# A change to a kernel

A Trainium2 kernel in raw Bass. Each change is traced through the code before it is run; then its result is given, and at the end why.

## The inputs

From the reference program:

~~~python
D_MODEL = 1024
BATCH = 1
SEQ = 256
DEPTH = 1
POOL_WINDOWS = (2, 4, 8, 16)
POOL_GROUPS = len(POOL_WINDOWS)
POOL_WIDTH = D_MODEL // 2
POOL_GROUP_DIM = POOL_WIDTH // POOL_GROUPS
ATTN_HEADS = 8
HEAD_DIM = 64
ATTN_WIDTH = ATTN_HEADS * HEAD_DIM
MOBA_BLOCK = 256
MOBA_TOPK = 3
MOBA_Q_CHUNK = 64
ROPE_THETA = 500000.0
ROT_DIM = HEAD_DIM // 4
N_BRANCHES = 2
IN_PROJ_WIDTH = POOL_WIDTH + 3 * ATTN_WIDTH + N_BRANCHES * D_MODEL
PEER_HEADS = 8
PEER_NKEYS = 128
PEER_EXPERTS = PEER_NKEYS * PEER_NKEYS
PEER_QDIM = 256
PEER_HALF = PEER_QDIM // 2
PEER_TOPK = 16
PEER_TOKEN_CHUNK = 128
EPS = 1e-6
NEG = -1e30
CHUNK = 64
N_HEADS_A = 8
N_HEADS_B = 8
D_A = N_HEADS_A * HEAD_DIM
D_B = N_HEADS_B * HEAD_DIM
D_MIX = D_A + D_B
N_LEFT_CHUNKS = 8
BAND_CHUNKS = N_LEFT_CHUNKS + 1
REL_CLIP = 128
Q_BLOCK = 128
D_FF = 2816
CONV_WIDTH = 3
LN_EPS = 1e-5
DEEPNORM_ALPHA = (2.0 * DEPTH) ** 0.25
DEEPNORM_BETA = (8.0 * DEPTH) ** -0.25
PROJ_COLS = 3 * D_A + N_HEADS_A + 3 * D_B
def setup_inputs(seed=0):
    out = dict(first_inputs(seed))
    for name, value in second_inputs(seed + 1).items():
        if name != "x":
            out[name + "_2"] = value
    return out
def setup_inputs(seed=0):
    import zlib
    import numpy as np
    out = dict(_drawn_inputs(seed))
    spreads = {}
    factors = {'b_ada': 4.549,
     'norm_mix_g': 8.0,
     'pool_scale': 3.049,
     'norm_ffn_g': 18.483,
     'norm_final_g': 2.731,
     'b_forget_2': 37.784,
     'rel_bias_2': 3.541,
     'ln1_b_2': 2.828,
     'conv_b_2': 6.493,
     'ln2_b_2': 2.839}
    for name, (base, spread) in spreads.items():
        noise = np.random.default_rng([zlib.crc32(name.encode()), seed]).standard_normal(out[name].shape)
        drawn = base * np.exp(spread * noise) if base else spread * noise
        out[name] = __import__('jax').numpy.asarray(drawn.astype(out[name].dtype))
    for name, factor in factors.items():
        out[name] = (out[name] * factor).astype(out[name].dtype)
    return out
~~~

## The kernel

This version passes the check below. Parts that the changes do not touch are left out, as marked.

~~~python
from collections import deque
from contextlib import ExitStack
import numpy as np
import concourse.bass as bass
from concourse import mybir
F32 = mybir.dt.float32
F32R = mybir.dt.float32r
U32 = mybir.dt.uint32
ALU = mybir.AluOpType
ACT = mybir.ActivationFunctionType
AX = mybir.AxisListType
P = 128
T = 256
D = 1024
KD = D // P
SLOT = 4096
NSLOT = 6
NW = 4
# ... lines 19 to 33 left out
        at += w
    return out, at
CONST_AT, CONST_N = offsets(CONST)
# ... lines 37 to 46 stand in the diff
    quarters = {"ada": 0, "in": 4, "br": 4, "out": 4, "keys": 0, "q": 0, "in2": 4, "out2": 4, "up": 4, "down": 4}
    return [(kind, i, slot, 2 if (kind, i) == ("down", 5) else quarters[kind])
            for kind, i, slot in chunks], len(first)
CHUNKS, N_FIRST = chunk_table()
USED = ("ada", "in", "br", "out", "keys", "q", "in2", "out2", "up", "down")
QUARTERS = [(kind, i, slot, z) for kind, i, slot, nq in sorted(CHUNKS, key=lambda c: (USED.index(c[0]), c[1])) for z in range(nq)]
QUARTER = {(kind, i, z): q for q, (kind, i, _, z) in enumerate(QUARTERS)}
# ... lines 54 to 65 stand in the diff
    for n in range(256):
        b = LATER_BUFS[n][0] if n in LATER_BUFS else queue.popleft()
        out.append((b, had.get(b)))
        queue.append(b)
        had[b] = n
    return out
ROW_BUFS = row_buffers()
def batch_behind(n):
# ... lines 74 to 84 stand in the diff
QUERY_PIECES, QUERY_PLAN = query_plan()
def route_plan():
    steps, at, credit, exps = [], STEPS_AHEAD, 0.0, {}
    for i, (b0, size) in enumerate(BATCHES):
# ... lines 89 to 105 left out
class Mark:
    def __init__(self, sem, step=1):
        self.sem, self.step, self.n, self.at, self.settled = sem, step, 0, {}, False
    def put(self, name):
        self.n += self.step
        assert self.at.get(name, self.n) == self.n, name
        assert self.settled == (name in self.at), name
        self.at[name] = self.n
        return self.sem, self.step
    def of(self, name):
        return self.at[name] if self.settled else 1
    def settle(self):
        self.n, self.settled = 0, True
# ... lines 119 to 121 left out
    def wait_ge(self, mark, name):
        n = mark.of(name)
        if self.passed.get(mark.sem.name, 0) < n:
            self.passed[mark.sem.name] = n
            self.e.wait_ge(mark.sem, n)
# ... lines 127 to 129 left out
class Banks:
    def __init__(self, where):
        self.free, self.where = [(b, ()) for b in range(8)], where
    def take(self, pe, name):
        b, events = self.free.pop(0)
        self.where[name] = b
# ... lines 136 to 138 left out
    def give(self, name, mark, event, *more):
        self.free.append((self.where[name], ((mark, event), *more)))
def build(nc, x_in, c_in, consts, bands_in, bmask_in, cols, relb, rows, w_ada, w_in, w_pool, w_br, w_out, w_q, keysT, uv, w_in2, w_f2,
          w_out2, w_up, w_down, out):
    with ExitStack() as ctx:
        def sb(name, shape, dt=F32):
            return ctx.enter_context(nc.sbuf_tensor(name, shape, dt))
        def sem(name):
            return ctx.enter_context(nc.semaphore(name))
        with nc.sbuf_tensor("ring_r", [P, NSLOT * SLOT], F32R) as ring_r:
# ... lines 149 to 155 left out
        h_sb = sb("h_sb", [P, KD, T])
# ... lines 157 to 159 left out
        with nc.sbuf_tensor("area_r", [P, 6 * 1024], F32R) as area_r:
# ... lines 161 to 172 left out
        mod = sb("mod", [P, 48])
# ... lines 174 to 176 left out
        ps = [ctx.enter_context(nc.psum_tensor(f"ps{i}", [P, 512], F32)) for i in range(8)]
# ... lines 178 to 185 left out
        ident, ones = K("ident"), K("ones")
        ALL, tile = slice(0, T), [slice(0, P), slice(P, T)]
        slots = [ring[:, i * SLOT:(i + 1) * SLOT] for i in range(NW)] + [util[:, 0:SLOT], util[:, SLOT:2 * SLOT]]
        slots_r = [ring_r[:, i * SLOT:(i + 1) * SLOT] for i in range(NW)] + [util_r[:, 0:SLOT], util_r[:, SLOT:2 * SLOT]]
        sources = {"ada": w_ada, "in": w_in, "br": w_br, "out": w_out, "q": w_q, "in2": w_in2, "out2": w_out2,
                   "up": w_up, "down": w_down}
        def quarter(q):
            kind, i, slot, z = QUARTERS[q]
            if kind in ("br", "out2"):
                def part(v):
                    return v.rearrange("p (k n) -> p k n", k=4)[:, :, z * 256:(z + 1) * 256]
            elif kind == "down":
                def part(v):
                    return v.rearrange("p (k n) -> p k n", k=4)[:, z:z + 1, :]
            else:
                def part(v):
# ... lines 202 to 204 left out
            hi = ring_r[:, a:a + w.shape[1] * w.shape[2]].rearrange("p (k n) -> p k n", k=w.shape[1])
# ... lines 206 to 209 left out
        A3r = area_r[:, :].rearrange("p (g j t) -> p g j t", g=6, j=4)
        A3 = area[:, :].rearrange("p (g j t) -> p g j t", g=6, j=4)
        qT, kT, yT, pT = A3[:, 1], A3[:, 2], A3[:, 4], A3[:, 5]
# ... lines 213 to 245 left out
        gate1 = area[:, 5 * D:6 * D]
# ... lines 247 to 249 left out
        def col(n, tt, what):
            c = 48 + 8 * tt + ("first", "sum", "squares", "part", "root", "rstd", "rstd alpha").index(what)
            return mx[:, c:c + 1]
        fz, fe, fl = small[0:8, 0:256], small[0:8, 256:512], small[0:8, 512:768]
        cum, ncum = stat[0:8, 0:256], stat[0:8, 256:512]
        hid_hi, hid_lo = three(util_r, 0, KF), three(area_r, 0, KF)
        vbuf = prob[:, :, :].rearrange("p a n -> p (a n)")[:, 0:1024].rearrange("p (a j t) -> p a j t", a=2, j=2)
# ... lines 257 to 262 stand in the diff
        stored = Mark(sem("s_stored"), 16)
        high = Mark(sem("s_high"))
        low = Mark(sem("s_low"))
# ... lines 266 to 272 stand in the diff
        def pair(name):
            return bank(name)[:, :].rearrange("p (j t) -> p j t", j=2)
        def unit(kind, i, z):
            return ("quarter", QUARTER[kind, i, z + 1])
# ... lines 277 to 297 left out
        def head_of(att, h):
            if att == 1:
                return qT, kT, vt, yT, h
            return (qa, ka, va, None, h) if h < 8 else (qb, kb, vb, None, h - 8)
        heads = {1: 8, 2: 16}
        cols_of = [slice(0, P), slice(P, 3 * P)]
        beside_high = {i: (16 + 2 * i, 17 + 2 * i) for i in range(4)}
# ... lines 305 to 311 stand in the diff
            sp = Engine(e)
            def load(n):
                kind, i, slot, _ = CHUNKS[n]
                earlier = [c for c in CHUNKS[:n] if c[2] == slot]
                if N_FIRST <= n < N_FIRST + NW:
                    sp.wait_ge(done, ("rows", last_rows[slot]))
                elif (kind, i) == ("q", 3):
                    sp.wait_ge(done, ("mix1", 1, 1))
                elif earlier:
                    sp.wait_ge(*released(*earlier[-1][0:2]))
                src = keysT if kind == "keys" else sources[kind][i]
                e.dma_start(slots[slot][:, 0:src.shape[-1]], src).then_inc(*loaded[slot].put((kind, i)))
            e.dma_start(csig[0:1, :], c_in).then_inc(*once["c"].put(0))
# ... lines 325 to 332 stand in the diff
            e.dma_start(wp, w_pool).then_inc(*once["wp"].put(0))
            for n in range(5, N_FIRST):
                if CHUNKS[n][0:2] == ("ada", 6):
                    sp.wait_ge(made, ("x low", 1, 7))
                    sp.wait_ge(done, ("tokens", 0, 1))
                    e.dma_start(bands, bands_in).then_inc(*once["bands"].put(0))
                load(n)
            sp.wait_ge(done, ("h2t", 1, 4))
            e.dma_start(g_fin[0:1, :], rows[0:1, :]).then_inc(*once["gf"].put(0))
            sp.wait_ge(arrived[255], 255)
            for n in range(N_FIRST, len(CHUNKS)):
                load(n)
                if CHUNKS[n][0:2] == ("in2", 3):
                    e.dma_start(util[:, 0:3072], relb).then_inc(*once["rb"].put(0))
                    e.dma_start(bmask, bmask_in).then_inc(*once["bk"].put(0))
                if CHUNKS[n][0:2] == ("up", 1):
                    sp.wait_ge(done, ("heads", 2, 7))
                    for z, name in enumerate(("g1", "b1")):
                        e.dma_start(ln1[z], rows[1 + z:2 + z, :].broadcast_to([P, D])).then_inc(*once[name].put(0))
                if CHUNKS[n][0:2] == ("up", 4):
                    sp.wait_ge(done, ("mix2", 1, 1))
                    for z, name in enumerate(("g2", "b2")):
                        e.dma_start(ln2[z], rows[3 + z:4 + z, :].broadcast_to([P, D])).then_inc(*once[name].put(0))
            for tt in range(2):
                for half in range(2):
                    sp.wait_ge(made, ("row shift", 5, tt, half))
                    e.dma_start(out[tt * P:(tt + 1) * P, HALF[half]], xt[:, tt, HALF[half]]).then_inc(
                        *stored.put((tt, half)))
            sp.wait_ge(stored, (1, 1))
# ... lines 362 to 379 left out
        def scalar(e):
            act = Engine(e)
            def split_high(*qs):
                for q in qs:
                    kind, i, slot, _ = QUARTERS[q]
                    w, _, hi = quarter(q)
                    act.wait_ge(loaded[slot], (kind, i))
                    if Q2 <= q < Q2 + HI:
                        act.wait_ge(done, ("rows", last_rows[NW + q % HI // 4]))
                    elif q >= HI and QUARTERS[q - HI][0:2] != ("in", 0):
                        act.wait_ge(done, quarter_read(q - HI))
                    e.activation(hi, w, ACT.Copy).then_inc(*high.put(q))
# ... lines 392 to 464 left out
            act.wait_ge(made, ("ada", 6, 3))
# ... lines 466 to 471 left out
            def xy_high(k):
                act.wait_ge(made, ("y", 1, k))
                act.wait_ge(done, ("heads", 1, 7))
                e.activation(A3r[:, 1, k, :], yT[:, k, :], ACT.Copy).then_inc(*acted.put(("xy high", k)))
            for i in range(11):
# ... lines 477 to 484 left out
                if i < 4:
                    act.wait_ge(done, ("window", i))
                    e.activation(pT[:, i, :], bank(("window", i))[:, 0:T], ACT.Copy).then_inc(*acted.put(("window", i)))
                if 1 <= i < 5:
                    g = i - 1
                    act.wait_ge(done, ("mix", g))
                    act.wait_ge(once["cl"], 0)
                    e.activation(pT[:, g, :], bank(("mix", g))[:, 0:T], ACT.Copy, scale=C("pscale")[:, g:g + 1]).then_inc(
                        *acted.put(("mix", g)))
                if i == 5:
                    for k in range(4):
                        act.wait_ge(acted, ("mix", k))
                        act.wait_ge(done, ("mix", 3))
                        e.activation(A3r[:, 0, k, :], pT[:, k, :], ACT.Copy).then_inc(*acted.put(("xp high", k)))
# ... lines 499 to 507 stand in the diff
            for half in range(2):
                act.wait_ge(done, ("gate1", half))
                act.wait_ge(done, ("quarter", 35))
                e.activation(gate1[:, HALF[half]], bank(("gate1", half))[:, :], ACT.Copy).then_inc(
                    *acted.put(("gate1", half)))
# ... lines 513 to 518 left out
            def shifted(tt, k):
                act.wait_ge(done, ("turned x1", tt, k // 4))
                act.wait_ge(made, "aff2")
                c = k % 4 * P
                e.activation(h_sb[:, k, tile[tt]], bank(("turned x1", tt, k // 4))[:, c:c + P], ACT.Identity,
                             bias=mod[:, 24 + k:25 + k], scale=aff[:, 8 + k:9 + k]).then_inc(
                    *acted.put(("shifted", tt, k)))
            def queries(h):
                copy_unit(("q", h), Q3[:, 2 * h:2 * h + 2, :])
# ... lines 528 to 532 left out
            def tile_queries(h, tt):
                act.wait_ge(done, ("q", h, tt))
                e.activation(Q3[:, 2 * h:2 * h + 2, tile[tt]],
                             bank(("q", h, tt))[:, 0:T].rearrange("p (j n) -> p j n", j=2), ACT.Copy).then_inc(
                    *acted.put(("q", h, tt)))
            def tile_scores(h, tt):
                act.wait_ge(done, ("scores", h, tt))
                e.activation(s_all[:, tt, 2 * h:2 * h + 2, :],
                             bank(("scores", h, tt))[:, 0:T].rearrange("p (j n) -> p j n", j=2), ACT.Copy).then_inc(
                    *acted.put(("scores", h, tt)))
            def turned_h2(tt, k0):
                act.wait_ge(done, ("h2t", tt, k0))
                e.activation(h2t[:, tt, k0 * P:(k0 + 4) * P], bank(("h2t", tt, k0))[:, :], ACT.Copy).then_inc(
                    *acted.put(("h2t", tt, k0)))
            def gate2_row(half):
                act.wait_ge(done, ("gate2", half))
                act.wait_ge(done, ("h2t", 1, 4))
                e.activation(gate2[:, HALF[half]], bank(("gate2", half))[:, :], ACT.Copy).then_inc(
                    *acted.put(("gate2", half)))
# ... lines 552 to 555 left out
            def forget_high():
                act.wait_ge(once["wf"], 0)
# ... lines 558 to 565 left out
            for k in range(4):
                shifted(0, k)
            tile_queries(0, 0)
            tile_scores(0, 0)
            turned_h2(0, 0)
            turned_h2(0, 4)
# ... lines 572 to 586 stand in the diff
                             bank(("turned x", n, tt, half))[:, :].rearrange("p (k t) -> p k t", k=4), ACT.Copy).then_inc(
                    *acted.put(("x high", n, tt, half)))
            for i, (b0, size) in enumerate(BATCHES):
                tt, k0 = divmod(b0, 128)
                if b0 == 136:
# ... lines 592 to 600 left out
                act.wait_ge(made, ("dot", b0 + size - 1))
                e.activation(ga, av[:, tt, k0:k0 + size], ACT.Gelu).then_inc(*acted.put(("gelu", b0)))
                for n in range(b0, b0 + size):
                    act.wait_ge(made, ("weight", b0))
                    if n >= 8:
# ... lines 606 to 618 stand in the diff
                    gain_row((b0 - 104) // 4)
                if b0 == 112:
                    forget_high()
# ... lines 622 to 686 left out
            def tap(i, z, dst):
                act.wait_ge(done, unit("up", i, z))
                for jj in range(2):
# ... lines 690 to 692 left out
                    e.activation(dst[:, jj, :], pair(unit("up", i, z))[:, jj, :], ACT.Identity, bias=cb[:, f:f + 1],
                                 scale=cw[:, 3 * f + 2:3 * f + 3]).then_inc(*acted.put(("tap", i, z, jj)))
# ... lines 695 to 715 left out
            act.wait_ge(made, ("hid low", 10))
# ... lines 717 to 719 left out
        def vector(e):
            dve = Engine(e)
            def split_low(*qs):
                for q in qs:
                    w, lo, hi = quarter(q)
                    dve.wait_ge(high, q)
                    e.tensor_tensor(lo, w, hi.bitcast(F32), ALU.subtract).then_inc(*low.put(q))
            def copy_unit(name, dst):
# ... lines 728 to 735 stand in the diff
                                           mod[:, 4 * c + j:4 * c + j + 1]).then_inc(*made.put(("ada", c, j)))
            def x_low(n, src3, hi3, k, span=ALL):
# ... lines 738 to 748 stand in the diff
                for j0 in (0, 2):
                    xs, ss = x3[:, j0:j0 + 2, :], scratch[:, j0:j0 + 2, :]
                    dve.wait_ge(done, ("rope", name, j0))
                    dve.wait_ge(once["ct2"], 0)
                    e.tensor_tensor(ss, pair(("rope", name, j0)), K("sinm").unsqueeze(1).broadcast_to([P, 2, T]),
                                    ALU.mult).then_inc(*made.put(("sin", name, j0)))
                    e.tensor_tensor(xs, xs, K("cosm").unsqueeze(1).broadcast_to([P, 2, T]), ALU.mult).then_inc(
# ... lines 756 to 766 left out
            def masked(att, i):
# ... lines 768 to 771 left out
                dve.wait_ge(once["ct2"], 0)
# ... lines 773 to 778 left out
            def pool_gated(z):
                dve.wait_ge(done, ("quarter", 32 + z))
                dve.wait_ge(acted, ("gate", 0))
                dve.wait_ge(done, unit("in", 7, 2))
                e.tensor_tensor(merged[:, 2 * z:2 * z + 2, :], pair(("quarter", 32 + z)), gates[:, 2 * z:2 * z + 2, :],
                                ALU.mult).then_inc(*made.put(("gated", z)))
# ... lines 785 to 791 left out
            def rows_added(n, tt, halves=range(2)):
                gate, gated = gate1 if n == 2 else gate2, gated_of[n]
# ... lines 794 to 806 left out
            def row_part(n, tt):
                dve.wait_ge(acted, ("row squares", n, tt, 0))
                e.tensor_scalar(col(n, tt, "part"), col(n, tt, "part"), 1.0 / D, K("eps"), ALU.mult, ALU.add).then_inc(
                    *made.put(("row part", n, tt)))
            def row_rstd(n, tt):
                dve.wait_ge(acted, ("root", n, tt))
                e.reciprocal(col(n, tt, "rstd"), col(n, tt, "root")).then_inc(*made.put(("row rstd", n, tt)))
            def row_diagonal(n, tt):
                row_rstd(n, tt)
                dve.wait_ge(made, ("row rstd", n, tt))
# ... lines 817 to 820 left out
                e.tensor_scalar(by_rstd[tt], ident, col(n, tt, "rstd"), None, ALU.mult).then_inc(
# ... lines 822 to 825 left out
            for half in range(2):
                dve.wait_ge(acted, ("csig", half))
                e.tensor_tensor(crow[:, HALF[half]], csig[:, HALF[half]], bank(("c row", half))[:, :], ALU.mult).then_inc(
# ... lines 829 to 831 left out
            def affine1(kh):
                four = slice(4 * kh, 4 * kh + 4)
                both = mod[:, 0:16].rearrange("p (a k) -> p a k", a=2)[:, :, four]
                dve.wait_ge(once["cl"], 0)
                dve.wait_ge(made, ("ada", 2 + kh, 3))
                e.tensor_tensor(both, both, C("b_ada")[:, 0:16].rearrange("p (a k) -> p a k", a=2)[:, :, four],
                                ALU.add).then_inc(*made.put(("mod1", kh)))
                dve.wait_ge(made, ("mod1", kh))
                e.scalar_tensor_tensor(aff[:, four], mod[:, 8 + 4 * kh:12 + 4 * kh], 1.0, C("g_mix")[:, four], ALU.add,
                                       ALU.mult).then_inc(*made.put(("aff1", kh)))
            ada(0)
# ... lines 843 to 862 stand in the diff
            split_low(20, 21)
            ada(7)
            split_low(*range(22, 26))
            for i in range(11):
                if i < 8:
                    masked(1, i)
# ... lines 869 to 892 stand in the diff
                dve.wait_ge(acted, ("gate", 1))
                e.tensor_tensor(g, pair(("quarter", 36 + z)), g, ALU.mult).then_inc(*made.put(("gated", 4 + z)))
                dve.wait_ge(made, ("gated", 4 + z))
                e.tensor_tensor(m, m, g, ALU.add).then_inc(*made.put(("merge", z)))
                dve.wait_ge(acted, ("xm high", z))
                e.tensor_tensor(lo_r[:, 2 * z:2 * z + 2, :], m, xm_hi[:, 2 * z:2 * z + 2, :].bitcast(F32),
                                ALU.subtract).then_inc(*made.put(("xm low", z)))
# ... lines 900 to 902 left out
            def shifted(tt):
                for k in range(4, KD):
                    dve.wait_ge(done, ("turned x1", tt, 1))
                    e.tensor_scalar(h_sb[:, k, tile[tt]], bank(("turned x1", tt, 1))[:, (k - 4) * P:(k - 3) * P],
                                    aff[:, 8 + k:9 + k], mod[:, 24 + k:25 + k], ALU.mult, ALU.add).then_inc(
                        *made.put(("shifted", tt, k)))
# ... lines 909 to 916 left out
            hi = small[:, 336:400].rearrange("p (j n) -> p j n", j=4)
# ... lines 918 to 944 left out
            def route(tt, h0, nh, mem):
# ... lines 946 to 968 left out
                e.tensor_copy(hi[:, 0:nh, :], ch[:, 0:nh, :]).then_inc(*made.put((*key, "hi")))
                dve.wait_ge(made, (*key, "col"))
                e.tensor_copy(lo[:, 0:nh, :], ci[:, 0:nh, :]).then_inc(*made.put((*key, "lo")))
                for z, pos in ((0, hi), (1, lo)):
                    yield
                    dve.wait_ge(made, (*key, "lo") if z == 0 else (*key, "picked", 0))
                    e.tensor_tensor(hot[:, 0:nh], pos[:, 0:nh, :].unsqueeze(3).broadcast_to(four),
                                    K("iota").unsqueeze(1).unsqueeze(1).broadcast_to(four), ALU.is_equal).then_inc(
# ... lines 977 to 991 left out
                e.tensor_tensor(g3, cv[:, 0:nh, :], cv[:, 0:nh, 0:1].broadcast_to([P, nh, 16]), ALU.subtract).then_inc(
# ... lines 993 to 999 left out
                e.tensor_tensor(g3, g3, mx[:, 40:40 + nh].unsqueeze(2).broadcast_to([P, nh, 16]), ALU.mult).then_inc(
                    *made.put(("gw", tt, h0 + nh - 1)))
                yield
            def advance(steps, n):
# ... lines 1004 to 1017 stand in the diff
                e.tensor_tensor(xg[3][:, tt, HALF[half]], xt[:, tt, HALF[half]], g_fin[:, HALF[half]], ALU.mult).then_inc(
                    *made.put(("row gain", 3, tt, half)))
            def x3_again(tt):
                dve.wait_ge(made, ("row rstd alpha", 3, tt))
                e.tensor_scalar(xt[:, tt, :], xg[3][:, tt, :], col(3, tt, "rstd alpha"), None, ALU.mult).then_inc(
                    *made.put(("x3", tt)))
            def turned_low(n, hi3, lo3, tt, half):
                dve.wait_ge(acted, ("x high", n, tt, half))
                e.tensor_tensor(lo3[:, 4 * half:4 * half + 4, tile[tt]],
                                bank(("turned x", n, tt, half))[:, :].rearrange("p (k t) -> p k t", k=4),
                                hi3[:, 4 * half:4 * half + 4, tile[tt]].bitcast(F32), ALU.subtract).then_inc(
                    *made.put(("x low", n, tt, half)))
            for i, (b0, size) in enumerate(BATCHES):
                tt, k0 = divmod(b0, 128)
                if b0 == 124:
                    dve.wait_ge(acted, "wf high")
                    e.tensor_tensor(wf_lo, wf[:, :].rearrange("p (k n) -> p k n", k=KD), wf_hi.bitcast(F32),
                                    ALU.subtract).then_inc(*made.put("wf low"))
# ... lines 1036 to 1197 left out
        def tensor(e):
            pe = Engine(e)
            banks = Banks(where)
            def group(name):
                return ps[banks.take(pe, name)]
            def wait_low(q):
                pe.wait_ge(low, q)
            def passes(q, x):
                _, lo, hi = quarter(q)
# ... lines 1207 to 1275 left out
            def values(att, i):
                _, _, v3, _, h = head_of(att, i)
                if i % 2 == 0:
                    group(("out", att, i // 2))
                r, pt = 64 * (i % 2), probT[:, i % 4, :]
                o = ps[where["out", att, i // 2]][r:r + 64, 0:T]
                pe.wait_ge(acted, ("turned", att, i))
                e.matmul(o, v3[:, 0, h * 64:(h + 1) * 64], pt[:, 0:T], start=True, stop=False)
                e.matmul(o[:, P:T], v3[:, 1, h * 64:(h + 1) * 64], pt[:, T:384], start=False, stop=True).then_inc(
                    *done.put(("pv", att, i)))
                if i % 2:
                    banks.give(("out", att, i // 2), made, ("y", att, i // 2))
            def turned_rows(tt):
                pe.wait_ge(made, ("row diagonal", 1, tt))
# ... lines 1290 to 1298 left out
            def turned_x1(tt):
                pe.wait_ge(made, ("row diagonal", 2, tt))
# ... lines 1301 to 1307 left out
            def spread(name, row, half):
                o = group((name, half))
                e.matmul(o[:, :], ones[0:1, :], row[0:1, HALF[half]], start=True, stop=True).then_inc(
                    *done.put((name, half)))
            pe.wait_ge(once["ct"], 0)
            pe.wait_ge(once["c"], 0)
            for half in range(2):
                spread("c row", csig, half)
                banks.give(("c row", half), made, ("crow", half))
            for tt in range(2):
                turned_rows(tt)
# ... lines 1319 to 1326 stand in the diff
                        ins = e.matmul(mixer[tt][:, :], h_sb[:, k, tile[tt]], w[:, k, :], start=(k == 0), stop=(k == KD - 1))
                    if k0 == 4:
                        ins.then_inc(*done.put(("tokens", 0, tt)))
            for tt in range(2):
                banks.give(("tokens", 0, tt), acted, ("u", tt))
# ... lines 1332 to 1340 left out
            rope("k")
            tokens("in", 3, 2, xs, lambda k: [])
# ... lines 1343 to 1366 stand in the diff
                    values(1, i - 3)
                if i < 4:
                    o = group(("window", i))
                    pe.wait_ge(once["bands"], 0)
# ... lines 1371 to 1375 left out
                if 1 <= i < 5:
                    g = i - 1
                    o = group(("mix", g))
                    pe.wait_ge(once["wp"], 0)
                    pe.wait_ge(acted, ("window", g))
# ... lines 1381 to 1400 stand in the diff
                a = NW * SLOT + (QUARTER["out", half, 0] % HI) * 1024
                wh = ring_r[:, a:a + 4096].rearrange("p (q k n) -> p k q n", q=4, k=KD)
                wl = slots_r[SLOT_OF["out", half]].rearrange("p (k n) -> p k n", k=KD)
                wait_low(QUARTER["out", half, 3])
                for k in range(KD):
                    pe.wait_ge(made, ("xm low", k // 2))
# ... lines 1407 to 1411 left out
            def queries(h, pieces):
                c = h // 2
                w = slots[SLOT_OF["q", c]].rearrange("p (k n) -> p k n", k=KD)
                pe.wait_ge(loaded[SLOT_OF["q", c]], ("q", c))
                for m in pieces:
                    if m == 0:
                        group(("q", h))
                    jj, k = divmod(m, KD)
                    z = 2 * (h % 2) + jj
                    for tt in range(2):
                        pe.wait_ge(made if k >= 4 else acted, ("shifted", tt, k))
# ... lines 1423 to 1427 left out
            def tile_queries(h, tt):
                w = slots[SLOT_OF["q", 0]].rearrange("p (k n) -> p k n", k=KD)
                o = group(("q", h, tt))
                pe.wait_ge(loaded[SLOT_OF["q", 0]], ("q", 0))
                for k in range(KD):
                    pe.wait_ge(made if k >= 4 else acted, ("shifted", tt, k))
                    for jj in range(2):
                        z = 2 * h + jj
                        ins = e.matmul(o[:, jj * P:(jj + 1) * P], w[:, k, z * P:(z + 1) * P], h_sb[:, k, tile[tt]],
                                       start=(k == 0 and jj == 0), stop=(k == KD - 1 and jj == 1))
                ins.then_inc(*done.put(("q", h, tt)))
                banks.give(("q", h, tt), acted, ("q", h, tt))
            def tile_scores(h, tt):
                o = group(("scores", h, tt))
                pe.wait_ge(loaded[SLOT_OF["keys", 0]], ("keys", 0))
                pe.wait_ge(acted, ("q", h, tt))
                for z in range(2):
                    ins = e.matmul(o[:, z * P:(z + 1) * P], Q3[:, 2 * h + z, tile[tt]], keys3[:, 2 * h + z, :], start=True,
                                   stop=True)
                ins.then_inc(*done.put(("scores", h, tt)))
                banks.give(("scores", h, tt), acted, ("scores", h, tt))
# ... lines 1449 to 1458 left out
            def turned_h2(tt, k0):
                o = group(("h2t", tt, k0))
                pe.wait_ge(made, ("shifted", tt, 7))
                pe.wait_ge(acted, ("shifted", tt, 3))
                for k in range(4):
                    ins = e.transpose(o[:, k * P:(k + 1) * P], h_sb[:, k0 + k, tile[tt]], ident)
                ins.then_inc(*done.put(("h2t", tt, k0)))
                banks.give(("h2t", tt, k0), acted, ("h2t", tt, k0))
            def gate2_row(half):
                o = group(("gate2", half))
                pe.wait_ge(made, "mod2")
                for k in range(4):
                    c = 40 + 4 * half + k
                    ins = e.matmul(o[:, k * P:(k + 1) * P], mod[:, c:c + 1].broadcast_to([P, P]), ident, start=True,
                                   stop=True)
                ins.then_inc(*done.put(("gate2", half)))
                banks.give(("gate2", half), acted, ("gate2", half))
            def gain_row(half):
                pe.wait_ge(once["gf"], 0)
# ... lines 1478 to 1483 left out
            tile_queries(0, 0)
            turned_h2(0, 0)
            turned_h2(0, 4)
            tile_scores(0, 0)
            mixed(1, 1)
# ... lines 1489 to 1500 stand in the diff
                    o = group(("turned x", 4, tt, half))
                    for k in range(4):
# ... lines 1503 to 1506 left out
            def turned_x(n, tt):
                pe.wait_ge(made, ("row diagonal", n, tt))
                for half in range(2):
                    pe.wait_ge(made, ("row gain", 3, tt, half) if n == 3 else ("row gain", 4, tt))
# ... lines 1511 to 1519 left out
            for n in range(256):
# ... lines 1521 to 1530 left out
                    if k == 127 and half == 0:
                        ins.then_inc(*done.put(("acc", tt)))
                ins.then_inc(*done.put(("rows", n)))
# ... lines 1534 to 1548 stand in the diff
            def both(k):
                return [("x low", 3, 0, k // 4), ("x low", 3, 1, k // 4)]
            columns("in2", 0, 0, xs, both, acted)
            o = group("forget")
            pe.wait_ge(made, "wf low")
# ... lines 1554 to 1675 left out
    def put(name, v):
        a, b = CONST_AT[name]
        c[:, a:b] = v
# ... lines 1679 to 1759 left out
def kernel(**inputs):
# ... lines 1761 to 1765 left out
    for name in NAMES:
        arrays[f"in_{name}"] = laid[name]
        args.append(nc.dram_tensor(f"in_{name}", laid[name].shape, F32, kind="ExternalInput").ap())
# ... lines 1769 to 1772 left out
~~~

## The check

Each version is built for the chip and then run in the instruction-level simulator with its race detector on. The run must end, and the outputs must be finite and agree with the reference within bounds. A version can fail by a data race, a semaphore race, a deadlock, NaN or inf, wrong values, a read of memory that it has not written, or a refusal by the build. The simulator fills memory that was never written with NaN and refuses most reads of bytes that still belong to an earlier tile.

## Change 1, to the kernel above

~~~diff
--- before.py
+++ after.py
@@ -37,10 +37,10 @@
 CONST_FIRST = CONST_AT["rot"][0]
 COLS_AT, COLS_N = offsets(COLS)
 def chunk_table():
-    first = [("ada", 0, 0), ("ada", 2, 1), ("in", 0, 4), ("ada", 1, 2), ("ada", 3, 3), ("in", 1, 0), ("ada", 4, 1),
-             ("in", 2, 2), ("in", 3, 3), ("ada", 6, 4), ("ada", 5, 1), ("in", 4, 0), ("in", 5, 2), ("ada", 7, 1),
+    first = [("ada", 0, 0), ("ada", 2, 1), ("in", 0, 4), ("ada", 1, 2), ("ada", 3, 3), ("in", 1, 0), ("in", 2, 2),
+             ("in", 3, 3), ("ada", 4, 1), ("ada", 6, 4), ("in", 4, 0), ("ada", 5, 1), ("in", 5, 2), ("ada", 7, 1),
              ("in", 6, 3), ("ada", 8, 1), ("br", 0, 0), ("ada", 9, 1), ("in", 7, 2), ("ada", 10, 1), ("br", 1, 3),
-             ("ada", 11, 1), ("out", 1, 2), ("out", 0, 1), ("keys", 0, 0), ("q", 0, 3), ("q", 1, 1), ("q", 2, 2), ("q", 3, 5)]
+             ("ada", 11, 1), ("out", 0, 2), ("out", 1, 1), ("keys", 0, 0), ("q", 0, 3), ("q", 1, 1), ("q", 2, 2), ("q", 3, 5)]
     then = ([("in2", i) for i in range(6)] + [("out2", 0), ("out2", 1)]
             + [("up", i) for i in range(11)] + [("down", i) for i in range(6)])
     chunks = first + [(kind, i, slot) for (kind, i), slot in zip(then, [1, 0, 3, 2] * 6 + [1])]
@@ -54,12 +54,12 @@
 SLOT_OF = {(kind, i): slot for kind, i, slot, _ in CHUNKS}
 Q2 = QUARTER["in2", 0, 0]
 FIRST_BUFS = ((4, 0), (4, 1), (0, 1), (5, 0), (5, 1), (3, 0), (3, 1))
-LATER_BUFS = {18: ((1, 0), 3), 19: ((1, 1), 3), 41: ((2, 0), 5), 42: ((2, 1), 5), 72: ((0, 0), 7)}
-BATCHES = [(n, 2) for n in range(0, 16, 2)] + [(n, 4) for n in range(16, 248, 4)] + [(n, 1) for n in range(248, 256)]
+LATER_BUFS = {26: ((1, 0), 3), 27: ((1, 1), 3), 58: ((2, 0), 5), 59: ((2, 1), 5), 93: ((0, 0), 7)}
+BATCHES = [(n, 2) for n in range(0, 96, 2)] + [(n, 4) for n in range(96, 248, 4)] + [(n, 1) for n in range(248, 256)]
 ROUTES = [(0, h, 1) for h in range(8)] + [(1, h, 2) for h in (0, 2, 4, 6)]
 ROUTE_STEPS = 16
 STEPS_AHEAD = 22
-EARLY_HEADS = 3
+EARLY_HEADS = 2
 TOKEN_CHUNKS = (("in", 0), ("in", 3), ("in2", 2), ("in2", 5))
 def row_buffers():
     queue, had, out = deque(FIRST_BUFS), {}, []
@@ -74,11 +74,12 @@
     return next(i for i, (b0, _) in enumerate(BATCHES) if b0 > n)
 def query_plan():
     pieces, plan = {}, {}
+    def row(m):
+        return m // 2 if m < 16 else 8 + 3 * (m - 16) // 4 if m < 32 else 20 + 15 * (m - 32) // 16
     for m in range(16 * (8 - EARLY_HEADS)):
-        pieces.setdefault(2 * m // 3, []).append((EARLY_HEADS + m // 16, m % 16))
-    plan[EARLY_HEADS - 1] = (None, 0, 0)
+        pieces.setdefault(row(m), []).append((EARLY_HEADS + m // 16, m % 16))
     for h in range(EARLY_HEADS, 8):
-        copied = batch_behind(2 * (16 * (h - EARLY_HEADS) + 15) // 3)
+        copied = batch_behind(row(16 * (h - EARLY_HEADS) + 15))
         scored = sum(BATCHES[copied])
         plan[h] = (copied, scored, batch_behind(scored))
     return pieces, plan
@@ -257,6 +258,7 @@
         gbuf = probT[:, :, :].rearrange("p a n -> p (a n)")[:, 0:1024].rearrange("p (a j t) -> p a j t", a=2, j=2)
         cw, cb = C("cw"), C("cb")
         loaded = [Mark(sem(f"s_chunk{i}"), 16) for i in range(NW + 2)]
+        half_loaded = {n: Mark(sem(f"s_half{n[0]}{n[1]}"), 16) for n in (("ada", 0), ("ada", 2), ("in", 0), ("ada", 1), ("ada", 3))}
         once = {n: Mark(sem("s_" + n), 16) for n in ("ct", "ct2", "cl", "x", "c", "bands", "wp", "wf", "rb", "bk", "gf", "g1", "b1", "g2", "b2")}
         arrived_in = {b: Mark(sem(f"s_rows{b[0]}{b[1]}"), 16) for b in bufs}
         arrived = [arrived_in[b] for b, _ in ROW_BUFS]
@@ -266,7 +268,7 @@
         done = Mark(sem("s_pe"))
         acted = Mark(sem("s_act"))
         made = Mark(sem("s_dve"))
-        marks = [*loaded, *once.values(), *arrived_in.values(), stored, high, low, done, acted, made]
+        marks = [*loaded, *half_loaded.values(), *once.values(), *arrived_in.values(), stored, high, low, done, acted, made]
         where = {}
         def bank(name):
             return ps[where.get(name, 0)]
@@ -305,7 +307,7 @@
         beside_high.update({i: (20 + i,) for i in range(4, 12)})
         beside_high.update({i: (17 + i,) for i in range(15, 19)})
         beside_in = {0: (26, 27), 3: (28, 29), 4: (30, 31)}
-        beside_br = {5: (32, 33), 6: (34, 35), 7: (36, 37), 8: (38, 39), 9: (40,), 10: (41, 42)}
+        beside_br = {5: (32, 33), 6: (34, 35), 7: (36, 37), 8: (38, 39), 9: (40,)}
         beside1 = [("in", 4 + (u + 1) // 2, 2 * ((u + 1) % 2)) for u in range(7)]
         beside2 = [("in2", 3 + u // 2, 2 * (u % 2)) for u in range(6)]
         def sync(e):
@@ -325,8 +327,19 @@
             e.dma_start(ct[:, 0:CONST_FIRST], consts[:, 0:CONST_FIRST]).then_inc(*once["ct"].put(0))
             e.dma_start(cl[:, :], cols).then_inc(*once["cl"].put(0))
             e.dma_start(x_sb[:, :, :].rearrange("p k t -> p (k t)"), x_in).then_inc(*once["x"].put(0))
-            for n in range(5):
-                load(n)
+            def load_half(kind, i, z):
+                slot = SLOT_OF[kind, i]
+                part = slice(2048 * z, 2048 * z + 2048)
+                e.dma_start(slots[slot][:, part], sources[kind][i][:, part]).then_inc(
+                    *(loaded[slot] if z else half_loaded[kind, i]).put((kind, i)))
+            for kind, i in (("ada", 0), ("ada", 2)):
+                load_half(kind, i, 0)
+                load_half(kind, i, 1)
+            load_half("in", 0, 0)
+            for kind, i in (("ada", 1), ("ada", 3)):
+                load_half(kind, i, 0)
+                load_half(kind, i, 1)
+            load_half("in", 0, 1)
             e.dma_start(ct[:, CONST_FIRST:], consts[:, CONST_FIRST:]).then_inc(*once["ct2"].put(0))
             e.dma_start(wf[:, :], w_f2).then_inc(*once["wf"].put(0))
             sp.wait_ge(made, ("crow", 1))
@@ -499,9 +512,10 @@
                 split_high(*beside_br.get(i, ()))
                 if i in (8, 9):
                     gate_sigmoid(i - 8)
-                if i == 10:
+                if i == 9:
                     for k in range(3):
                         xy_high(k)
+            split_high(41, 42)
             xy_high(3)
             split_high(43)
             sqrt_table(44)
@@ -572,15 +586,10 @@
             row_squares(2, 1)
             row_root(2, 1)
             tile_queries(1, 0)
+            for k in range(4):
+                shifted(1, k)
             tile_scores(1, 0)
             gate_exp(*ROUTES[0])
-            for k in range(4):
-                shifted(1, k)
-            for h in range(2):
-                tile_queries(h, 1)
-            for h in range(2):
-                tile_scores(h, 1)
-            queries(2)
             def turned_high(n, dst3, tt, half):
                 act.wait_ge(done, ("turned x", n, tt, half))
                 e.activation(dst3[:, 4 * half:4 * half + 4, tile[tt]],
@@ -606,13 +615,18 @@
                         act.wait_ge(done, ("rows", n - 8))
                     e.activation(diag[:, n % 8, :], ident, ACT.Copy, scale=wt[:, tt, n % 128:n % 128 + 1]).then_inc(
                         *acted.put(("diag", n)))
+                for h in range(EARLY_HEADS):
+                    if b0 == 2:
+                        tile_queries(h, 1)
+                    if b0 == 6:
+                        tile_scores(h, 1)
                 for h, (copied, _, read) in QUERY_PLAN.items():
                     if i == copied:
                         queries(h)
                     if i == read:
                         scores(h)
-                if b0 in (68, 72):
-                    turned_h2(1, b0 - 68)
+                if b0 in (84, 88):
+                    turned_h2(1, b0 - 84)
                 if b0 in (92, 96):
                     gate2_row((b0 - 92) // 4)
                 if b0 in (104, 108):
@@ -728,8 +742,8 @@
                 dve.wait_ge(done, name)
                 e.tensor_copy(dst, pair(name)).then_inc(*made.put(name))
             def ada(c):
-                dve.wait_ge(loaded[SLOT_OF["ada", c]], ("ada", c))
                 for j in range(4):
+                    dve.wait_ge(half_loaded["ada", c] if c < 4 and j < 2 else loaded[SLOT_OF["ada", c]], ("ada", c))
                     wv = slots[SLOT_OF["ada", c]][:, j * D:(j + 1) * D]
                     dve.wait_ge(made, ("crow", 1))
                     e.tensor_tensor_reduce(wv, crow, wv, 1.0, 0.0, ALU.mult, ALU.add,
@@ -738,11 +752,11 @@
                 dve.wait_ge(acted, ("x high", n, k))
                 e.tensor_tensor(lo_r[:, k, span], src3[:, k, span], hi3[:, k, span].bitcast(F32), ALU.subtract).then_inc(
                     *made.put(("x low", n, k)))
-            def four_low(name, src3, dst3):
-                for k in range(4):
+            def four_low(name, ks):
+                src3, dst3, hi3 = (pT, A3r[:, 5], A3r[:, 0]) if name == "xp" else (yT, A3r[:, 4], A3r[:, 1])
+                for k in ks:
                     dve.wait_ge(acted, (name + " high", k))
-                    hi = A3r[:, 0 if name == "xp" else 1, k, :]
-                    e.tensor_tensor(dst3[:, k, :], src3[:, k, :], hi.bitcast(F32), ALU.subtract).then_inc(
+                    e.tensor_tensor(dst3[:, k, :], src3[:, k, :], hi3[:, k, :].bitcast(F32), ALU.subtract).then_inc(
                         *made.put((name + " low", k)))
             def rope(name):
                 x3, scratch = rope_of[name]
@@ -843,20 +857,20 @@
             ada(2)
             affine1(0)
             ada(1)
+            ada(3)
+            affine1(1)
             for k in range(4):
                 x_low(1, h_sb, hi_r, k)
-            ada(3)
-            affine1(1)
             split_low(4, 5)
             for k in range(4, 8):
                 x_low(1, h_sb, hi_r, k)
-            split_low(6, 7)
+            split_low(*range(6, 12))
             ada(4)
-            split_low(*range(8, 12))
-            ada(6)
             split_low(12, 13)
             rope("q")
-            split_low(*range(14, 18))
+            split_low(14, 15)
+            ada(6)
+            split_low(16, 17)
             ada(5)
             split_low(18, 19)
             rope("k")
@@ -869,24 +883,26 @@
                 if 1 <= i <= 8:
                     normed(1, i - 1)
                 split_low(*beside_in.get(i, ()))
-                if i in (0, 2, 5, 7):
-                    ada({0: 8, 2: 9, 5: 10, 7: 11}[i])
+                if i in (0, 1, 3, 5):
+                    ada({0: 8, 1: 9, 3: 10, 5: 11}[i])
+                if i == 10:
+                    four_low("xy", range(3))
                 if i >= 4 and i % 2 == 0:
                     attended(1, i - 3)
-                if i == 8:
+                if i == 6:
                     dve.wait_ge(made, ("ada", 11, 3))
                     e.tensor_tensor(mod[:, 16:48], mod[:, 16:48], C("b_ada")[:, 16:48], ALU.add).then_inc(*made.put("mod2"))
                     dve.wait_ge(made, "mod2")
                     e.scalar_tensor_tensor(aff[:, 8:16], mod[:, 32:40], 1.0, C("g_ffn"), ALU.add, ALU.mult).then_inc(
                         *made.put("aff2"))
                 if i == 6:
-                    four_low("xp", pT, A3r[:, 5])
+                    four_low("xp", range(4))
                 split_low(*beside_br.get(i, ()))
                 if i >= 8:
                     pool_gated(i - 8)
-            four_low("xy", yT, A3r[:, 4])
+            four_low("xy", (3,))
             pool_gated(3)
-            split_low(43)
+            split_low(*range(41, 44))
             for z in range(4):
                 m, g = merged[:, 2 * z:2 * z + 2, :], gates[:, 8 + 2 * z:10 + 2 * z, :]
                 dve.wait_ge(done, ("quarter", 36 + z))
@@ -1004,14 +1020,15 @@
                 for _ in range(n):
                     next(steps, None)
             routing = (step for group in ROUTES for step in route(*group, area[:, 4096:6144]))
-            advance(routing, 14)
+            advance(routing, 8)
             rows_added(2, 1, (1,))
+            advance(routing, 2)
+            row_part(2, 1)
             advance(routing, 1)
-            row_part(2, 1)
             row_diagonal(2, 1)
-            advance(routing, 1)
+            advance(routing, 3)
             shifted(1)
-            advance(routing, STEPS_AHEAD - 16)
+            advance(routing, STEPS_AHEAD - 14)
             def row_gain(tt, half):
                 dve.wait_ge(made, ("rows added", 3, tt, half))
                 dve.wait_ge(acted, ("gain", half))
@@ -1319,8 +1336,8 @@
             xs = hi_r, lo_r
             mixer = [group(("tokens", 0, tt)) for tt in range(2)]
             w = slots[SLOT_OF["in", 0]].rearrange("p (k n) -> p k n", k=KD)
-            pe.wait_ge(loaded[SLOT_OF["in", 0]], ("in", 0))
             for k0 in (0, 4):
+                pe.wait_ge(loaded[SLOT_OF["in", 0]] if k0 else half_loaded["in", 0], ("in", 0))
                 for tt in range(2):
                     for k in range(k0, k0 + 4):
                         pe.wait_ge(acted, ("modulated", k))
@@ -1343,24 +1360,29 @@
             columns("in", 4, 0, xs, lambda k: [], acted)
             pe.wait_ge(made, ("roped", "k", 2))
             pe.wait_ge(acted, ("v", 3, 1))
-            def branch(br, z):
+            def branch(br, z, ks=range(4)):
                 name, x_hi, x_lo = (("xp low", A3r[:, 0], A3r[:, 5]), ("xy low", A3r[:, 1], A3r[:, 4]))[br]
                 q = QUARTER["br", br, z]
-                o = group(("quarter", q))
+                if ks[0] == 0:
+                    group(("quarter", q))
+                o = ps[where["quarter", q]]
                 wait_low(q)
-                for jj in range(2):
-                    for k in range(4):
-                        pe.wait_ge(made, (name, k))
+                for k in ks:
+                    pe.wait_ge(made, (name, k))
+                    for jj in range(2):
                         for n, (w, x3) in enumerate(passes(q, (x_hi, x_lo))):
                             ins = e.matmul(o[:, jj * T:(jj + 1) * T], w[:, k, jj * P:(jj + 1) * P], x3[:, k, :],
-                                           start=(k == 0 and n == 0), stop=(k == 3 and n == 2))
-                ins.then_inc(*done.put(("quarter", q)))
-                banks.give(("quarter", q), made, ("gated", 4 * br + z))
+                                           start=(jj == 0 and k == 0 and n == 0), stop=(jj == 1 and k == 3 and n == 2))
+                if ks[-1] == 3:
+                    ins.then_inc(*done.put(("quarter", q)))
+                    banks.give(("quarter", q), made, ("gated", 4 * br + z))
             for i in range(11):
                 if i < 8:
                     head_scores(1, i)
                 if i < 7:
                     columns(*beside1[i], xs, lambda k: [], acted)
+                if i >= 7:
+                    branch(0, i - 7)
                 if 2 <= i <= 9:
                     turn(1, i - 2)
                 if i >= 3:
@@ -1381,20 +1403,20 @@
                     e.matmul(o[:, 0:T], wp[:, g * P:(g + 1) * P], pT[:, g, :], start=True, stop=True).then_inc(
                         *done.put(("mix", g)))
                     banks.give(("mix", g), acted, ("mix", g))
-                if i >= 7:
-                    branch(0, i - 7)
-            for z in range(4):
+            for half in range(2):
+                o = group(("gate1", half))
+                pe.wait_ge(made, "mod2")
+                for k in range(4):
+                    c = 16 + 4 * half + k
+                    ins = e.matmul(o[:, k * P:(k + 1) * P], mod[:, c:c + 1].broadcast_to([P, P]), ident, start=True,
+                                   stop=True)
+                ins.then_inc(*done.put(("gate1", half)))
+                banks.give(("gate1", half), acted, ("gate1", half))
+            for ks in (range(3), range(3, 4)):
+                for z in range(2):
+                    branch(1, z, ks)
+            for z in (2, 3):
                 branch(1, z)
-                if z == 0:
-                    for half in range(2):
-                        o = group(("gate1", half))
-                        pe.wait_ge(made, "mod2")
-                        for k in range(4):
-                            c = 16 + 4 * half + k
-                            ins = e.matmul(o[:, k * P:(k + 1) * P], mod[:, c:c + 1].broadcast_to([P, P]), ident,
-                                           start=True, stop=True)
-                        ins.then_inc(*done.put(("gate1", half)))
-                        banks.give(("gate1", half), acted, ("gate1", half))
             def mixed(tt, half):
                 o = group(("mix1", tt, half))[:, :]
                 o4 = o.rearrange("p (q n) -> p q n", q=4)
@@ -1489,12 +1511,8 @@
             tile_queries(1, 0)
             turned_x1(1)
             tile_scores(1, 0)
-            for h in range(2):
+            for h in range(EARLY_HEADS):
                 tile_queries(h, 1)
-            queries(2, range(8))
-            for h in range(2):
-                tile_scores(h, 1)
-            queries(2, range(8, 16))
             def shift_x(tt):
                 pe.wait_ge(once["b1"], 0)
                 for half in range(2):
@@ -1534,15 +1552,18 @@
                 if k == 127:
                     for half in range(2):
                         banks.give(("acc", tt, half), made, ("gated rows", 3, tt, half))
+                if n == 5:
+                    for h in range(EARLY_HEADS):
+                        tile_scores(h, 1)
                 for h, m in QUERY_PIECES.get(n, ()):
                     queries(h, (m,))
                 for h, (_, scored, _) in QUERY_PLAN.items():
                     if n == scored:
                         scores(h)
-                if n in (62, 64):
-                    turned_h2(1, 2 * (n - 62))
-                if n in (84, 86):
-                    gate2_row((n - 84) // 2)
+                if n in (82, 84):
+                    turned_h2(1, 2 * (n - 82))
+                if n in (88, 90):
+                    gate2_row((n - 88) // 2)
                 if n in (96, 98):
                     gain_row((n - 96) // 2)
             turned_x(3, 1)
~~~

### Trace

1. Hunks in order.
- `chunk_table`: order and slots change ("out" 0 in slot 2, "out" 1 in slot 1).
- `LATER_BUFS` 26, 27, 58, 59, 93; batches of 2 up to 96; `EARLY_HEADS` 2; `query_plan` uses `row(m)`.
- `half_loaded`: five new semaphores, added to `marks`.
- `beside_br[10]` dropped; quarters 41, 42 split after the loop.
- `sync`: the first five chunks are loaded as 2048-column halves.
- ACT: `xy_high(0..2)` at i=9; `shifted(1,k)` before `tile_scores(1, 0)`; tile 1 queries and scores inside the batch loop; `turned_h2` moved.
- DVE: waits in `ada`, signature of `four_low`, order of splits and adas, routing advances 8, 2, 1, 3, 8.
- PE: `in 0` waits, `branch` split by `ks`, gate1 moved, tile scores at n=5, turns at 82/84, gate2 at 88/90.

2. Half loads. HWDGE completion is not FIFO per issuing engine, and the two halves raise different semaphores. Does each reader wait for both? `ada` c<4: j=0,1 read columns 0..2047 and wait on `half_loaded`; j=2,3 read 2048..4095 and wait on `loaded`. For `in 0`, with k rows of 512, k 0..3 is the first half and waits on `half_loaded["in", 0]`; k 4..7 waits on `loaded[4]`. Each half semaphore gets a single 16. Closed by the wait line inside the `j` loop and the one inside `k0`.

3. Reuse of those slots. The first five table entries are unchanged, so `range(5, N_FIRST)` skips exactly the halved ones. Slot 4 is refilled by ada 6, behind `("tokens", 0, 1)`. The release of an ada presumably names its last column; the body of `released` is left out. Column 3 comes after both half waits on DVE.

4. New DMA order against DVE. Queue: in1, in2, in3, ada4, ada6, in4, ada5, in5, ada7, in6, ada8, br0, ada9, in7, ada10, br1, ada11, out0, out1. DVE splits 6..11 (in1, in2) before ada4; neither load needs ada4. Ada6 needs x low 7 and tokens 0, both earlier. In4 needs quarters 4..7 read, and their splits precede. ACT waits for `("ada", 6, 3)` late, close to its 11-trip loop; does that wait sit before it splits 14, 15, which DVE now takes before ada6? Those lines are left out; the place of the wait, beside the gate work that follows v, makes a cycle unlikely but not impossible.

5. Adas in the loop. DVE i=1 takes ada9, queued behind br0, which needs in4 read: PE i=0 reads its last unit, quarters 18, 19, split before the loop. DVE i=3 takes ada10, behind in7, whose quarters 28, 29 DVE already split in that trip. DVE i=5 takes ada11, behind br1, needing in6 read at PE i=4; `attended(1, 1)` at DVE i=4 already needed PE i=4's later `values(1, 1)`. Then mod2 at i=6 follows `("ada", 11, 3)`. No cycle.

6. Branch 0 moved to the front of PE trips 7..10. Trip 7 needs xp low, made at DVE i=6, which needs pv 3 from PE i=6, and quarter 32's low from DVE i=5. Satisfied without PE i=7.

7. `xy_high(0..2)` at ACT i=9 waits for y(1,2), from `attended(1, 5)` at DVE i=8, which needs PE i=8's values 5. It overwrites the qT group, and `("heads", 1, 7)` guards that. DVE makes the three lows at i=10 before `attended(1, 7)`, each touching only its own k slice; slice 3 is not disturbed. `four_low` picks groups 0/5 for xp and 1/4 for xy, the same as before.

8. Branch accumulation. Now k is outer and jj inner over one 512-column bank. A second start at jj=1 would clear bits for jj=0. The code has one start, at `jj == 0 and k == 0 and n == 0`. The PSUM page of the Trainium skill says a start clears bits over the whole bank in the written quadrants, and later matmuls overwrite where the bit is clear. So jj=1's first write overwrites and later ones add. With `ks` = 0..2 then 3, z=0 and z=1 are in different banks. The values are right.

9. Banks at the end of the loop, FIFO of 8. Before trip 7 the queue is mix3, hs5, col5, turn3, hs6, col6, turn4, out1. Takes: hs7, br0, turn5, out2, br1, turn6, br2, turn7 use these; out3 gets hs7's bank, br3 gets br0's (gated 0, DVE i=8), gate1 gets turn5's and br1's (gated 1, DVE i=9), branch (1,0) and (1,1) get turn6's and out2's, (1,2) gets br2's (gated 2, DVE i=10). None of these events needs the waiting PE instruction. Gate1's ACT write over the pT group waits for `("quarter", 35)`, so branch 0's reads are over.

10. Splits 41..43 after the loop: ACT waits for reads of 33..35, issued by PE trips 8..10. Out 0 occupies slot 2 after in7 (PE i=6). `mixed` takes its slot from `SLOT_OF`, so the swap follows.

11. Tile 1. DVE runs 8+2+1 = 11 routing steps before `row_diagonal(2, 1)`, while ACT now does `gate_exp` after `shifted(1,k)`, which needs that diagonal. Does any of the 11 steps wait for the exp? The exp follows the softmax subtraction, which comes after both picks, near the end of 16 steps; old code ran 15 steps there and had `gate_exp` first. With 11 the cycle appears avoided. After the diagonal ACT can reach the exp through `tile_scores(1, 0)`. The sum is 22 = `STEPS_AHEAD`.

12. Batch loop. PE issues tile 1 queries before row 0; ACT copies at b0=2, PE scores at n=5, ACT reads at b0=6 after diags 6, 7. PE row 5 needs only diag 5 from b0=4. Banks: acc takes two, q2 one, scores at n=5 use turned x1's banks; score 2 at n=10 uses tile query (0,1)'s, already copied.

13. `row(m)`: head 2 rows 0..7, head 3 rows 8..19, heads 4, 5 rows 20..49, heads 6, 7 up to 79. Head 2: copied at b0=8, scored n=10, read b0=12. Head 7: batch 80, scored 82, read 84. Buffers reused at 26, 58 and 93 come after rows 19, 49 and 82, so PE can advance. Turns at 82/84 follow score 7, ACT reads at 84/88; gate2 88/90 against 92/96; 104, 108, 112, 124, 136 are still batch starts. The last `h_sb` query read is row 79. `route_plan`'s body is left out; whether head 2's route can start before its score copy at b0=12 is unseen.

14. Weighing: no printed line gives a fault. The riskiest new access is the first-half read, closed by the `half_loaded` waits; the single start in `branch` closes the PSUM risk. The residual risk is a hang in the unseen ACT order or routing plan. The forecast is a pass.

Verdict before the run: it passes the check (chance of passing: 77 in 100).

### Result

The version passed the check. It also gave the right result on a Trainium2 chip.

## Why change 1 passed

A near version failed with a data race:

~~~text
RaceCondition: Single-core race (core 0)
READ(h_sb) without proper synchronization with prior op WRITE(h_sb) that updates s_gf to 16, but this READ only waited on s_gf >= 0. The prior op is SDMA packets on HWDGE queue of SP (qSPDynamicHW) engines 0 (#42 on engine 0).
Prior Instruction I-118 :  SP DMACopy wait:S[s_pe]>=180 out=[dt.float32@h_sb_set+1024:[[2048, 1], [1, 1024]]] in=[dt.float32@in_rows_set:[[1024, 1], [1, 1024]]] queue=qSPDynamicHW mode=Copy oob_is_err=True cce_op=AluOpType.bypass single_packet=False ant_dge_precooked=True  update:S[s_gf]+=16
[cut]
~~~

From that version to this one:

~~~diff
--- before.py
+++ after.py
@@ -626,6 +626,6 @@
                     if i == read:
                         scores(h)
-                if b0 in (68, 72):
-                    turned_h2(1, b0 - 68)
+                if b0 in (84, 88):
+                    turned_h2(1, b0 - 84)
                 if b0 in (92, 96):
                     gate2_row((b0 - 92) // 4)
@@ -1561,8 +1561,8 @@
                     if n == scored:
                         scores(h)
-                if n in (62, 64):
-                    turned_h2(1, 2 * (n - 62))
-                if n in (84, 86):
-                    gate2_row((n - 84) // 2)
+                if n in (82, 84):
+                    turned_h2(1, 2 * (n - 82))
+                if n in (88, 90):
+                    gate2_row((n - 88) // 2)
                 if n in (96, 98):
                     gain_row((n - 96) // 2)
~~~

The place that nearly broke is the load of `g_fin`. The message shows that DMA, I-118, writing 1,024 elements at `h_sb_set+1024` in one partition. With `T = 256` that is `h_sb` k 4 to 7.

Its guard is `sp.wait_ge(done, ("h2t", 1, 4))`. This orders the write behind the PE transposes, and behind earlier PE work, but not behind query matmuls issued later.

The new `row(m)` puts the last piece, m = 95, at row 20 + 15·63//16 = 79. In the near version `turned_h2(1, 4)` came at n = 64, when pieces up to m = 79 had been issued. Head 7, m = 80 to 95, followed at rows 65 to 79, and its k ≥ 4 pieces read the bytes the DMA may replace. The message does not name the reader, so this pair is likely.

Here `if n in (82, 84)` puts the event at row 84, after all `h_sb` query reads. The ACT copies move along to `b0 in (84, 88)`. In the kernel before the change the last piece was at row 2·79//3 = 52, ahead of row 64.

The deciding rule comes from code and message: the event that frees a buffer must follow its last reader.

The trace in hindsight. The forecast was right. Step 13 came nearest: "The last `h_sb` query read is row 79" and "Turns at 82/84 follow score 7" are both correct. It never linked them to `sp.wait_ge(done, ("h2t", 1, 4))` and the `g_fin` load, so the riskiest overwrite stayed unexamined, and step 14 named the half loads and the single start instead. 

The pass settles, for the simulated run, the unseen ACT order in step 4, the guess in step 11 that 11 routing steps stop short of the exp, and the unseen `route_plan` in step 13. Steps 3 and 4 also rested on left-out lines.

To carry over. When a change spreads the reads of a buffer over later loop rows, find every DMA that reuses those bytes and check that the event it waits for is issued after the new last read.
